# A change to a kernel

A Trainium2 kernel in raw Bass. Each change is traced through the code before it is run; then its result is given, and at the end why.

## The inputs

From the reference program:

~~~python
D_MODEL = 1024
BATCH = 1
SEQ = 512
DEPTH = 2
GRID_W = 64
CTX_LEN = 256
EPS = 1e-6
F_GROUPS = 4
F_GROUP_DIM = D_MODEL // 16
F_WIDTH = F_GROUPS * F_GROUP_DIM
M_HEADS = 4
M_HEAD_DIM = 3 * D_MODEL // 32
M_WIDTH = M_HEADS * M_HEAD_DIM
M_CHUNK = 64
K_CONV = 5
A_HEADS = 4
A_NOPE = 64
A_ROPE = 32
A_V = 3 * D_MODEL // 32
A_WIDTH = A_HEADS * A_V
Q_LORA = D_MODEL // 4
KV_LORA = D_MODEL // 8
Q_BLOCK = 128
ROPE_THETA = 10000.0
MLP_HIDDEN = 4 * D_MODEL
IN_WIDTHS = (F_WIDTH, M_WIDTH, M_WIDTH, M_WIDTH, M_WIDTH, 4 * M_HEADS, Q_LORA, KV_LORA, A_ROPE)
IN_WIDTH = F_WIDTH + 4 * M_WIDTH + 4 * M_HEADS + Q_LORA + KV_LORA + A_ROPE
MIX_WIDTH = F_WIDTH + M_WIDTH + A_WIDTH
HEAD_DIM = 64
A_Q_HEADS = 8
A_KV_HEADS = 2
B_GROUPS = ((128, 1), (512, 4), (2048, 16))
B_HEADS = 4
N_B = len(B_GROUPS)
D_FF = 4 * D_MODEL
A_Q_W = A_Q_HEADS * HEAD_DIM
A_KV_W = A_KV_HEADS * HEAD_DIM
B_W = B_HEADS * HEAD_DIM
IN_W = sum(IN_SIZES)
_drawn_inputs = setup_inputs
def setup_inputs(seed=0):
    out = dict(first_inputs(seed))
    for name, value in second_inputs(seed + 1).items():
        if name != "x":
            out[name + "_2"] = value
    return out
def setup_inputs(seed=0):
    import zlib
    import numpy as np
    out = dict(_drawn_inputs(seed))
    spreads = {}
    factors = {'g_norm1': 8.0,
     'g_norm2': 4.667,
     'g_mlstm': 8.0,
     'g_q_norm': 8.0,
     'g_kv_norm': 8.0,
     'g_final': 3.007,
     'g_mix_2': 4.308,
     'q_norm_a_2': 8.0,
     'k_norm_a_2': 8.0,
     'q_norm_b_2': 8.0,
     'k_norm_b_2': 8.0}
    for name, (base, spread) in spreads.items():
        noise = np.random.default_rng([zlib.crc32(name.encode()), seed]).standard_normal(out[name].shape)
        drawn = base * np.exp(spread * noise) if base else spread * noise
        out[name] = __import__('jax').numpy.asarray(drawn.astype(out[name].dtype))
    for name, factor in factors.items():
        out[name] = (out[name] * factor).astype(out[name].dtype)
    return out
~~~

## The kernel

This version passes the check below. Parts that the changes do not touch are left out, as marked.

~~~python
from contextlib import ExitStack, contextmanager
import concourse.bass as bass
from concourse import mybir
P = 128
D = 1024
KC = D // P
S = 512
C = 256
T_ALL = S + C
NT = S // P
NTC = T_ALL // P
EPS = 1e-6
MH, MD = 4, 96
NOPE, ROPE, AV = 64, 32, 96
FG = 64
HID = 4096
# ... lines 17 to 24 stand in the diff
PQA, PKA, PQB = 64, 65, 66
MODT = 24
MASK_COLS = 2 * 448 + 2 * P
MOD_FIRST, MOD_RING = 6, 3
MOD_EARLY, MOD_NORM, MOD_FOLD = 14, 4, 6
# ... lines 30 to 35 left out
AX = mybir.AxisListType
# ... lines 37 to 46 left out
    def next(self, key, k=1):
        self.count[key] = self.count.get(key, 0) + k
        return self._value(key)
    def now(self, key, more=0):
        return self._value(key) + more
# ... lines 52 to 69 left out
def segments(n):
    return [(0, S)] if n == S else [(0, S), (S, n)]
def program(nc, io, per_pass):
    with ExitStack() as ctx:
        def sb(name, shape, dt=F32):
            return ctx.enter_context(nc.sbuf_tensor(name, shape, dt))
        def sem(name):
            return ctx.enter_context(nc.semaphore(name))
        x = sb("x", [P, KC, T_ALL])
        h_hi = sb("h_hi", [P, KC, T_ALL], F32R)
        h_lo = sb("h_lo", [P, KC, T_ALL], F32R)
        u_hi = sb("u_hi", [P, 4, T_ALL], F32R)
        u_lo = sb("u_lo", [P, 4, T_ALL], F32R)
# ... lines 83 to 86 left out
        ident = sb("ident", [P, P])
        ones = sb("ones", [P, P])
        prm = sb("prm", [P, PCOLS])
# ... lines 90 to 94 left out
        small = sb("small", [P, 80])
        mxg = sb("mxg", [P, 32])
        pp = [ctx.enter_context(nc.psum_tensor(f"pair{i}", [P, PAIR_COLS], F32)) for i in range(4)]
        H32, U32 = h_hi[:].bitcast(F32), u_hi[:].bitcast(F32)
# ... lines 99 to 115 left out
        tile_used = sem("tile_used")
        job_act = sem("job_for_act")
        job_dve = sem("job_for_dve")
        pair_free = [sem(f"pair_free{i}") for i in range(4)]
# ... lines 120 to 123 left out
        own_pool = sem("own_pool")
        const_in = {n: sem(f"const_in_{n}") for n in ("start", "fourier", "mla", "gqa", "dilated", "prm")}
        mod_in = [sem(f"mod_in{i}") for i in range(MOD_FIRST)]
        mod_used = sem("mod_used")
        act_dve = sem("act_dve")
        act_pool = sem("act_pool")
        act_pe = sem("act_pe")
        dve_act = sem("dve_act")
        dve_pe = sem("dve_pe")
        pool_dve = sem("pool_dve")
        pool_act = sem("pool_act")
        dve_pool = sem("dve_pool")
# ... lines 136 to 139 left out
        weighted = sem("scores_weighted")
        sq_free = sem("square_free")
# ... lines 142 to 153 stand in the diff
        x_done = sem("x_chunk_final")
        h_ready = sem("h_chunk_ready")
# ... lines 156 to 219 left out
        a_cq = area(0, 2, T_ALL)
        a_ckv = area(1536, T_ALL)
        a_sq = area(2304, 2, T_ALL)
        a_acc = area(3840, T_ALL)
        a_r = area(4608, T_ALL)
# ... lines 225 to 238 stand in the diff
        b_sin = area(2 * P + S, S)
        B0 = 2 * P + 2 * S
# ... lines 241 to 264 left out
        d_y = [x[:, 2 * i:2 * i + 2, S:T_ALL] for i in range(2)]
        d_sum, d_res = x[:, 4:6, S:T_ALL], x[:, 6:8, S:T_ALL]
# ... lines 267 to 273 stand in the diff
        c_mx = small[:, 38:44]
# ... lines 275 to 298 stand in the diff
            out = []
            for kv in range(2):
                r, m = slice(64 * kv, 64 * kv + 64), slice(64 * kv, 64 * kv + 8)
                out.append(([(g_qh[r, j, :], g_kh[r, :]), (g_ql[r, j, :], g_kh[r, :]), (g_qh[r, j, :], g_kl[r, :])],
# ... lines 303 to 355 left out
        def _(sp):
# ... lines 357 to 366 left out
            for slot in range(2):
                sp.wait_ge(w_lo_done, t.next(w_lo_done))
                sp.dma_start(raw[slot][:], io["wt"][slot]).then_inc(raw_in[slot], 16)
# ... lines 370 to 377 left out
            with t.loop(n_tiles // 2 - 1, "tiles") as i:
                for slot in range(2):
                    sp.wait_ge(w_lo_done, t.next(w_lo_done))
                    sp.dma_start(raw[slot][:], io["wt"][i * 2 + (2 + slot)]).then_inc(raw_in[slot], 16)
# ... lines 382 to 384 left out
            sp.dma_start(io["out"], x[:, :, 0:S]).then_inc(out_done, 16)
            sp.wait_ge(out_done, 16)
        @block.tensor
        def _(pe):
            t = Tally(pe, "pe", per_pass)
            pe.sem_inc(tile_used, 2)
            pe.sem_inc(mod_used, MOD_FIRST)
# ... lines 392 to 397 stand in the diff
                pe.sem_inc(phase_seen, 1)
            def take_pair(p):
                pe.wait_ge(pair_free[p], t.next(pair_free[p]))
            def pair_read(p):
                pe.wait_ge(pair_free[p], t.now(pair_free[p], 1))
            def tile():
                slot = t.tile % 2
                t.tile += 1
                pe.wait_ge(w_lo_done, t.next("w_pe") + 2)
                return w_hi[slot], w_lo[slot]
            def passes(w, r):
                return ((w[0], r[0]), (w[0], r[1]), (w[1], r[0]))
            def feature_job(w, kc, rows, c0, m, width, rhs, n, p, signal, k_wait=None):
# ... lines 411 to 430 left out
            def plain_job(p, parts, signal):
                take_pair(p)
                for out, a, b, first, last in parts:
                    mm = pe.matmul(out, a, b, start=first, stop=last)
                if signal is not None:
                    mm.then_inc(signal, 1)
# ... lines 437 to 562 left out
            def mlstm(n):
# ... lines 564 to 590 left out
                for h in range(MH):
# ... lines 592 to 610 left out
                    for j in range(NTC):
# ... lines 612 to 615 left out
                        for d in range(2):
                            pe.wait_ge(weighted, t.next(weighted))
                            for lo, hi in spans(j, d, ctx_q)[0]:
                                for at in range(lo, hi, P):
                                    i = at // P
                                    col = i * 97 if i < NT else S + (i - NT) * 97
                                    first = j == i == 0 or j == i == NT
                                    mm = pe.matmul(pp[2 + d][:, col:col + 97], wgt[d][j % 2][:, at:at + P],
                                                   va[:, j, h, :], start=first, stop=j == NTC - 1,
                                                   skip_group_check=True)
                            if d == 1:
                                mm.then_inc(pv_done, 1)
# ... lines 628 to 700 stand in the diff
                    if k_wait:
                        k_wait(k)
                    for i, (a, b) in enumerate(passes(w, H)):
                        mm = pe.matmul(bank(slot), a[:, k * width + c0:k * width + c0 + P], b[:, k, 0:S],
                                       start=(k == 0 and i == 0), stop=(k == KC - 1 and i == 2))
                mm.then_inc(signal, 1)
            def bank_rope(slot, sq, qg):
                pair_read(slot)
                take_pair(2)
                pe.matmul(bank(2), b_blk, sq, start=True, stop=True).then_inc(job_act, 1)
                take_pair(3)
                pe.matmul(bank(3), b_perm, qg, start=True, stop=True).then_inc(job_dve, 1)
# ... lines 713 to 816 left out
                def maxima(n, b):
                    if n != 1:
                        pe.wait_ge(rope_done, t.next(rope_done, 2) + 2)
                    take_unit(b)
                    scores(n, b, False).then_inc(dl_scores, 1)
# ... lines 822 to 964 left out
        def _(act):
# ... lines 966 to 969 left out
            def barrier():
                act.drain().then_inc(phase, 1)
                act.wait_ge(phase, t.next(phase, 4))
                act.sem_inc(phase_seen, 1)
            def finish(ins, *signals):
                ins.then_inc(own_act, 1)
                act.wait_ge(own_act, t.next(own_act))
                for s in signals:
                    act.sem_inc(s, 1)
            def split():
                slot = t.tile % 2
                t.tile += 1
                act.wait_ge(raw_in[slot], t.next(raw_in[slot], 16))
                act.wait_ge(tile_used, t.next("split"))
                act.activation(w_hi[slot][:], raw[slot][:], ACT.Copy).then_inc(w_hi_done, 1)
            def job(last=False):
                if last:
                    act.wait_ge(tile_used, t.now("split", 1))
                else:
                    act.wait_ge(job_act, t.next(job_act))
            def rsqrt_mean(out, psum, width, p, to=act_dve):
                finish(act.activation(out, psum, ACT.Ln, bias=eps[0:out.shape[0], 0:1], scale=1.0 / width),
                       *([pair_free[p]] if p is not None else []))
                act.activation(out, out, ACT.Exp, scale=-0.5).then_inc(to, 1)
# ... lines 994 to 1098 left out
            def mlstm(n):
# ... lines 1100 to 1139 left out
                for h in range(MH):
# ... lines 1141 to 1146 left out
                    for a in range(2):
                        act.wait_ge(dve_act, t.next(dve_act))
                        lo = 0 if a or ctx_q else 258
                        act.activation(ce[a][:, lo:770], co[a][:, lo:770], ACT.Sigmoid).then_inc(act_dve, 1)
                    if h + 1 < MH:
                        project()
                    act.wait_ge(dve_act, t.next(dve_act))
# ... lines 1154 to 1159 left out
                    for j in range(NTC):
# ... lines 1161 to 1165 left out
                        for d in range(2):
                            row = 32 * d + h
                            for src, lo, hi in decay_parts(j, d, ctx_q):
                                ins = act.activation(dec[d][j % 2][:, lo:hi], src[:, lo:hi], ACT.Exp,
                                                     bias=ac[:, j, row:row + 1])
                            ins.then_inc(act_dve, 1)
                normalise()
# ... lines 1173 to 1225 stand in the diff
                        square(4 * i + c, n)
            def rope_scaled(slot, col, qg, sq):
                act.wait_ge(rope_done, t.next(rope_done))
                act.activation(qg, bank(slot), ACT.Copy, scale=prm[:, col:col + 1]).then_inc(act_pool, 1)
                act.activation(sq, bank(slot), ACT.Square).then_inc(pair_free[slot], 1)
# ... lines 1231 to 1233 left out
            def gqa():
                act.dma_start(arena[:, 0:B0], io["brope"][0]).then_inc(const_in["gqa"], 16)
# ... lines 1236 to 1239 left out
                def values(i, slot, last):
                    job(last=last)
                    src = bank(slot)[:, 0:2 * P].rearrange("p (a b) -> p a b", b=P)
                    act.activation(g_va[0][:, 2 * i:2 * i + 2, 0:64], src[:, :, 0:64], ACT.Copy)
                    act.activation(g_va[1][:, 2 * i:2 * i + 2, 64:128], src[:, :, 64:128], ACT.Copy)\
                       .then_inc(pair_free[slot], 1)
# ... lines 1246 to 1263 left out
                def sums(j):
                    act.wait_ge(st_used, t.now("st_base") + 4 * (j + 1) + 3)
                    act.activation(g_sum[0:64, :], bank(4 + 2 * (j % 2))[64:128, :], ACT.Copy)
                    act.activation(g_sum[64:128, :], bank(5 + 2 * (j % 2))[0:64, :], ACT.Copy).then_inc(act_dve, 1)
                def high(j):
                    act.wait_ge(dve_act, t.next(dve_act))
                    act.activation(u6_hi[:, j, :], g_y[j % 2], ACT.Copy).then_inc(act_dve, 1)
# ... lines 1271 to 1293 left out
                def values(i):
                    job(last=i == 1)
                    for a in range(2):
                        src = bank(i)[:, a * 256:(a + 1) * 256].rearrange("p (r h d) -> p r h d", r=2, h=2)
                        ins = act.activation(placed(0, 2 * i + a, slice(0, 2)), src, ACT.Copy)
                    ins.then_inc(pair_free[i], 1)
# ... lines 1300 to 1319 left out
                def sums():
                    act.wait_ge(dl_used, t.next(dl_used, 4) + 3)
                    act.activation(d_sum[0:64], halves(bank(6)[64:128, :]), ACT.Copy)
                    act.activation(d_sum[64:128], halves(bank(7)[0:64, :]), ACT.Copy).then_inc(act_dve, 1)
                def high(pr):
                    act.activation(halves(u6_hi[:, 4 + pr, :]), d_y[pr], ACT.Copy).then_inc(act_dve, 1)
# ... lines 1326 to 1409 left out
        def _(dve):
            t = Tally(dve, "dve", per_pass)
            dve.sem_inc(w_lo_done, 2)
# ... lines 1413 to 1419 stand in the diff
            dve.sem_inc(dl_unit_free, 1)
            dve.sem_inc(dl_out_free, 1)
            dve.sem_inc(mod_folded, MOD_RING)
            def barrier():
                dve.drain().then_inc(phase, 1)
                dve.wait_ge(phase, t.next(phase, 4))
                dve.sem_inc(phase_seen, 1)
            def finish(ins, *signals):
                ins.then_inc(own_dve, 1)
                dve.wait_ge(own_dve, t.next(own_dve))
                for s in signals:
                    dve.sem_inc(s, 1)
# ... lines 1432 to 1438 left out
            def job(last=False):
                if last:
                    dve.wait_ge(tile_used, t.now("split", 1))
                else:
                    dve.wait_ge(job_dve, t.next(job_dve))
            def heard(k=1):
                dve.wait_ge(act_dve, t.next(act_dve, k))
# ... lines 1446 to 1597 left out
            def mlstm(n):
# ... lines 1599 to 1665 left out
                for h in range(MH):
# ... lines 1667 to 1693 left out
                    for j in range(NTC):
                        job()
                        dve.wait_ge(pv_done, t.next(pv_done))
                        for d in range(2):
                            cols, _ = spans(j, d, ctx_q)
# ... lines 1699 to 1705 left out
                                finish(ins, weighted, pair_free[S_PAIR[j]], decay_free)
                    dve.wait_ge(pv_done, t.now(pv_done, 2))
# ... lines 1708 to 1769 stand in the diff
                dve.wait_ge(pool_dve, t.next(pool_dve))
                finish(dve.tensor_tensor(tm, tm, qc, ALU.add))
                heard()
                finish(dve.tensor_tensor(tm, tm, root, ALU.mult))
                finish(dve.tensor_copy(hi, source))
                finish(dve.tensor_tensor(lo, source, back, ALU.subtract), rope_done)
            def gqa():
# ... lines 1777 to 1779 left out
                def maxima(j):
                    for i in range(NT):
                        dve.wait_ge(max_scores, t.next(max_scores))
                        src = pp[2 + i % 2][:].rearrange("p (a b) -> p a b", b=S)
                        dve.tensor_reduce(g_mx[:, i, 2 * j:2 * j + 2], src, AX.X, ALU.max).then_inc(max_done, 1)
# ... lines 1785 to 1839 left out
                def by_key(n, b):
                    masked(n, b).then_inc(dl_masked, 1)
# ... lines 1842 to 1930 left out
        def _(pool):
# ... lines 1932 to 1934 left out
            def barrier():
                pool.drain().then_inc(phase, 1)
                pool.wait_ge(phase, t.next(phase, 4))
                pool.sem_inc(phase_seen, 1)
# ... lines 1939 to 1951 left out
            def mlstm(n):
# ... lines 1953 to 1960 left out
                ins.then_inc(pool_dve, 1)
                for h in range(MH):
                    pool.wait_ge(act_pool, t.next(act_pool))
                    pool.wait_ge(dve_pool, t.next(dve_pool))
                    for j in range(NTC):
# ... lines 1966 to 1968 left out
                        for d in range(2):
                            diag = spans(j, d, ctx_q)[1]
                            sign = 1 if d == 0 else -1
                            ins = pool.affine_select(out=dec[d][j % 2][:, diag:diag + P], in_=negm_b[d][:, diag:diag + P],
# ... lines 1973 to 1978 stand in the diff
                    pool.wait_ge(rope_done, t.next(rope_done))
                    pool.tensor_tensor(qc[i % 2], qg[i % 2], b_cos, ALU.mult).then_inc(pool_dve, 1)
            pool.memset(ones[:], 1.0)
            pool.memset(eps[:], EPS)
            barrier()
            for layer in range(2):
# ... lines 1985 to 1991 stand in the diff
            for layer in range(2, 4):
# ... lines 1993 to 2007 left out
def _w_tile(w, cols=None, rows=P):
    import numpy as np
    k = w.shape[0] // rows
    t = np.zeros((P, TILE), w.dtype)
    t[:rows, :k * w.shape[1]] = w.reshape(k, rows, -1).transpose(1, 0, 2).reshape(rows, -1)
    return t
# ... lines 2014 to 2021 left out
def _weights(a):
    import numpy as np
    tiles = []
    fw, mw = 256, MH * MD
    for l in range(2):
# ... lines 2027 to 2029 left out
        cq0, ckv0, kr0 = g0 + 16, g0 + 16 + 256, g0 + 16 + 256 + 128
# ... lines 2031 to 2041 left out
        for h in range(MH):
            tiles += qk[h + 1:h + 2]
            tiles.append(_w_tile(w[:, o0 + MD * h:o0 + MD * (h + 1)]))
        om = o[fw:fw + mw]
# ... lines 2046 to 2056 stand in the diff
        tiles += _mlp_tiles(a["w_up"][l], a["w_down"][l])
    for l in range(2):
        w = a["w_in_2"][l]
        heads = [np.concatenate([w[:, 64 * b:64 * b + 64] for b in (j, j + 4)], 1) for j in range(4)]
        keys, values = w[:, 512:640], w[:, 640:768]
# ... lines 2062 to 2088 left out
def _constants():
    import numpy as np
    f4 = np.float32
# ... lines 2092 to 2101 left out
    parts = []
# ... lines 2103 to 2108 left out
    row, col = np.arange(S) // 64, np.arange(S) % 64
# ... lines 2110 to 2119 left out
        (np.concatenate([np.cos(v) for v in (a16[0], a16[0], a16[1], a16[1])]),
         np.concatenate([-np.sin(a16[0]), np.sin(a16[0]), -np.sin(a16[1]), np.sin(a16[1])]),
         np.arange(64).reshape(2, 2, 16)[:, ::-1].reshape(-1)),
# ... lines 2123 to 2135 left out
    mask = np.concatenate([band[:, 64:], band, band, band[:, :192], near, comb], 1).astype(f4)
    return dict(fconst=fconst, mrope=mrope, brope=brope, mask=mask, ident=np.eye(P, dtype=f4))
B_COLS = 2 * P + 2 * S
def _pack(a):
    import numpy as np
    f4 = np.float32
    out = _constants()
    out["wt"] = _weights(a)
    def cols(v):
        return v.reshape(-1, P).T
    x = np.concatenate([a["x"][0], a["ctx"][0]], 0)
    out["xt"] = np.ascontiguousarray(x.T.reshape(KC, P, T_ALL).transpose(1, 0, 2).reshape(P, -1))
    out["gfin"] = np.ascontiguousarray(cols(a["g_final"]))
# ... lines 2149 to 2155 stand in the diff
        b, w = (a["b_mod"], a["w_mod"]) if first else (a["b_ada_2"], a["w_ada_2"])
        g1, g2 = (a["g_norm1"], a["g_norm2"]) if first else (a["g_mix_2"], a["g_mlp_2"])
# ... lines 2158 to 2163 left out
        if first:
            prm[l, :, PGQ:PGQ + 2] = cols(a["g_q_norm"][i])
            prm[l, :, PGKV] = a["g_kv_norm"][i]
            bg = a["b_gates"][i].reshape(2, 2, MH)
            for d in range(2):
                prm[l, 32 * d:32 * d + MH, PBI] = bg[d, 0]
# ... lines 2170 to 2180 stand in the diff
            for g in range(3):
                prm[l, :, PQB + 2 * g] = np.tile(a["q_norm_b_2"][i, g], 2)
                prm[l, :, PQB + 2 * g + 1] = np.tile(a["k_norm_b_2"][i, g], 2)
    out.update(prm=prm, cv=np.ascontiguousarray(cv.transpose(1, 0, 2, 3).reshape(P, -1)), modw=modw, headw=headw)
    return out
_OUT = (P, KC, S)
def build(nc, arrays, per_pass):
    io = {k: nc.dram_tensor(f"in_{k}_dram", v.shape, F32, kind="ExternalInput").ap() for k, v in arrays.items()}
    io["out"] = nc.dram_tensor("out_dram", _OUT, F32, kind="ExternalOutput").ap()
# ... lines 2190 to 2202 left out
~~~

## The check

Each version is built for the chip and then run in the instruction-level simulator with its race detector on. The run must end, and the outputs must be finite and agree with the reference within bounds. A version can fail by a data race, a semaphore race, a deadlock, NaN or inf, wrong values, a read of memory that it has not written, or a refusal by the build. The simulator fills memory that was never written with NaN and refuses most reads of bytes that still belong to an earlier tile.

## Change 1, to the kernel above

~~~diff
--- before.py
+++ after.py
@@ -17,8 +17,7 @@
 GRP = 512
 TILE = 2048
 PAIR_COLS = 1024
-QS, KS, VS = 128, 64, 96
-HEADW = 2 * QS + KS + VS
+HEADW = MH * (2 * P + NOPE + AV)
 PCOLS = 128
 NEG = -1e30
 PB, PG1, PG2, PGQ, PGKV, PBI, PBF, PCONV, PGM = 0, 48, 56, 64, 66, 67, 68, 69, 109
@@ -142,12 +141,12 @@
         rope_done = sem("rope_done")
         pv_done = sem("pv_done")
         num_free = sem("num_free")
-        bias_done = sem("softmax_bias_done")
-        probs_t = sem("probs_transposed")
-        probs_sb = sem("probs_in_sbuf")
-        o_done = sem("o_done")
-        y_done = sem("y_scaled")
-        yt_free = sem("y_transposed_free")
+        mla_ready = sem("mla_head_split")
+        mla_scores = sem("mla_scores_for_max")
+        mla_shift = sem("mla_shift_ready")
+        mla_by_key = sem("mla_scores_by_key")
+        mla_used = sem("mla_probs_used")
+        mla_y = sem("mla_output_split")
         head_w = sem("head_weights_in")
         out_done = sem("out_done")
         x_in = sem("x_in")
@@ -225,14 +224,20 @@
         a_cos = area(5376, S)
         a_sin = area(5888, S)
         a_hw = area(6400, HEADW)
-        a_qt = area(6944, T_ALL, parts=96)
-        a_kt = area(7712, T_ALL, parts=96)
-        a_t1 = area(8480, S, parts=96)
-        a_t2 = area(8992, S, parts=96)
-        a_vh = area(9504, NTC, AV)
-        a_p = [area(10080 + i * T_ALL, T_ALL) for i in range(2)]
-        a_pt = [area(11616 + i * T_ALL, T_ALL) for i in range(2)]
-        a_y = [area(13152 + i * P, P) for i in range(2)]
+        A0 = 6400 + HEADW
+        a_va = area(A0, NTC, MH, P)
+        a_p = [area(A0 + NTC * MH * P + i * T_ALL, T_ALL) for i in range(3)]
+        a_t1 = area(A0 + NTC * MH * P + 3 * T_ALL, S)
+        a_t2 = area(A0 + NTC * MH * P + 3 * T_ALL + S, S)
+        a_sum = area(A0 + NTC * MH * P + 3 * T_ALL + 2 * S, T_ALL, parts=96)
+        a_q = [a_sq[0:96, i, :] for i in range(2)]
+        a_kn = [a_r[0:64, :], a_acc[0:64, :]]
+        a_y = a_acc[0:96, :]
+        a_kr, a_ks = a_p[0], a_p[1]
+        q_hi, q_lo, q_32 = ([v[0:96, h, :] for h in range(MH)] for v in (h_hi, h_lo, H32))
+        k_hi, k_lo, k_32 = ([v[0:96, MH + h, :] for h in range(MH)] for v in (h_hi, h_lo, H32))
+        a_shift, a_sel = u_lo[0:MH, 3, :], u_hi[0:MH, 3, 0:P]
+        a_mx = mxg[:, 0:NTC * MH].rearrange("p (a b) -> p a b", b=MH)
         b_perm = area(0, P)
         b_blk = area(P, P)
         b_cos = area(2 * P, S)
@@ -267,7 +272,6 @@
         d_mx = [mxg[:, 8 * i:8 * i + 8].rearrange("p (a b) -> p a b", b=2) for i in range(3)]
         gate = [area(i * KC * S, KC, S) for i in range(2)]
         mx_f = [area(2 * KC * S + i * S, S) for i in range(4)]
-        mxc, nbc, rsc, rrc = (small[:, i * 8:(i + 1) * 8] for i in range(4))
         g_mx = mxg[:].rearrange("p (a b) -> p a b", b=8)
         cvec = small[:, 0:64].rearrange("p (a b c) -> p a b c", b=KC, c=2)
         c_den = small[:, 32:38]
@@ -275,24 +279,6 @@
         c_rd = [small[:, 44:50], small[:, 50:56]]
         c_ss = small[:, 56:62]
         c_rr = small[:, 62:68]
-        def head_units(n_q, q, k, v, scale, dv, chunks_ctx, p, pt, y):
-            out = []
-            for i in range(n_q):
-                ctx_q = i >= NT
-                keys = [(S, T_ALL)] if ctx_q else [(0, S), (S, T_ALL)]
-                lo, hi = keys[0][0], keys[-1][1]
-                out.append(dict(
-                    s=[(q[:, i * P:(i + 1) * P], k[:, a:b], a, b) for a, b in keys], lo=lo, hi=hi, scale=scale,
-                    mask=None, v=[(c, v[:, c // P, :]) for c in range(lo, hi, P)], dv=dv, p=p[i % 2], pt=pt[i % 2],
-                    y=y[i % 2], y_col=0, yt=(dv, (i % NT) * P), end=i in (NT - 1, n_q - 1)))
-            return out
-        def steps(units):
-            return range(len(units) + 4)
-        def mla_dest(h, n):
-            def dest(u):
-                a, b = (0, S) if u < NT else (S, T_ALL)
-                return pp[3][0:96, S:S + b - a], u_hi[0:96, h, a:b], U32[0:96, h, a:b], u_lo[0:96, h, a:b]
-            return dest
         def bank(b):
             return pp[b // 2][:, (b % 2) * S:(b % 2 + 1) * S]
         def gqa_halves(j):
@@ -392,6 +378,7 @@
             pe.sem_inc(pv_done, 2)
             pe.sem_inc(st_used, 3)
             pe.sem_inc(dl_used, 3)
+            pe.sem_inc(mla_used, 3)
             def barrier():
                 pe.drain().then_inc(phase, 1)
                 pe.wait_ge(phase, t.next(phase, 4))
@@ -628,73 +615,112 @@
                 turn_output()
                 pe.wait_ge(dve_pe, t.next(dve_pe))
                 out_proj(MH, MD, n, 2, 4, 512)
-            def attend(units):
-                m = len(units)
-                for k in steps(units):
-                    if k < m:
-                        u = units[k]
-                        p = k % 2
-                        take_pair(p)
-                        for a, b, lo, hi in u["s"]:
-                            mm = pe.matmul(pp[p][:, lo:hi], a, b, start=True, stop=True)
-                        mm.then_inc(job_dve, 1)
-                    if 0 <= k - 2 < m:
-                        pe.wait_ge(probs_sb, t.next(probs_sb))
-                    if 0 <= k - 1 < m:
-                        u = units[k - 1]
-                        pair_read((k - 1) % 2)
-                        for c, _ in u["v"]:
-                            mm = pe.transpose(pp[2][:, c:c + P], u["p"][:, c:c + P], ident[:])
-                        mm.then_inc(probs_t, 1)
-                    if 0 <= k - 3 < m:
-                        u = units[k - 3]
-                        pe.wait_ge(y_done, t.next(y_done))
-                        if u["yt"]:
-                            width, col = u["yt"]
-                            if col == 0:
-                                pe.wait_ge(yt_free, t.next(yt_free))
-                            mm = pe.transpose(pp[3][0:width, S + col:S + col + P], u["y"][:, 0:width], ident[:])
-                            if u["end"]:
-                                mm.then_inc(job_act, 1)
-                    if 0 <= k - 2 < m:
-                        u = units[k - 2]
-                        for i, (c, v) in enumerate(u["v"]):
-                            mm = pe.matmul(pp[3][:, 0:u["dv"]], u["pt"][:, c:c + P], v,
-                                           start=(i == 0), stop=(i == len(u["v"]) - 1))
-                        mm.then_inc(o_done, 1)
             def mla(n):
                 barrier()
                 w = tile()
                 for c in range(2):
                     feature_job(w, KC, P, c * P, P, 256, H, n, c, tile_used if c else job_act)
+                w = tile()
+                feature_job(w, KC, P, 0, P, 256, H, T_ALL, 2, job_act)
+                feature_job(w, KC, P, P, P, 256, H, T_ALL, 3, tile_used)
                 pe.wait_ge(dve_pe, t.next(dve_pe))
                 plain_job(0, [(pp[0][:, a:b], ones[:], a_acc[:, a:b], True, True) for a, b in segments(n)], job_act)
+                pair_read(2)
+                plain_job(1, [(pp[1][:, a:b], ones[:], a_ks[:, a:b], True, True) for a, b in segments(T_ALL)], job_act)
+                def queries(h, p):
+                    plain_job(p, [(pp[p][:, a:b], a_hw[:, (2 * h + k) * P:(2 * h + k + 1) * P], a_cq[:, k, a:b],
+                                   k == 0, k == 1) for k in range(2) for a, b in segments(n)], job_dve)
+                def keys(i, p):
+                    at = 2 * MH * P + i * P
+                    plain_job(p, [(pp[p][:, a:b], a_hw[:, at:at + P], a_ckv[:, a:b], True, True)
+                                  for a, b in segments(T_ALL)], job_act)
+                def values(i, p):
+                    at = 2 * MH * P + MH * NOPE
+                    plain_job(p, [(pp[p][:, a * S:a * S + MH * AV], a_ckv[:, (2 * i + a) * P:(2 * i + a + 1) * P],
+                                   a_hw[:, at:at + MH * AV], True, True) for a in range(2)], job_act)
+                def three(a, b):
+                    return ((a[0], b[0]), (a[1], b[0]), (a[0], b[1]))
+                def maxima(h):
+                    pe.wait_ge(mla_ready, t.next(mla_ready))
+                    for i in range(n // P):
+                        p = 2 + i % 2
+                        take_pair(p)
+                        for m, (q, k) in enumerate(three((q_hi[h], q_lo[h]), (k_hi[h], k_lo[h]))):
+                            for a, b in ([(0, S), (S, T_ALL)] if i < NT else [(S, T_ALL)]):
+                                mm = pe.matmul(pp[p][:, a:b], q[:, i * P:(i + 1) * P], k[:, a:b],
+                                               start=(m == 0), stop=(m == 2))
+                        mm.then_inc(mla_scores, 1)
+                def by_key(s):
+                    h, c = s // NTC, s % NTC
+                    take_pair(s % 2)
+                    cols = segments(S if c < NT else n)
+                    for m, (k, q) in enumerate(three((k_hi[h], k_lo[h]), (q_hi[h], q_lo[h]))):
+                        for a, b in cols:
+                            pe.matmul(pp[s % 2][:, a:b], k[:, c * P:(c + 1) * P], q[:, a:b], start=(m == 0), stop=False)
+                    if s == 0:
+                        pe.wait_ge(mla_shift, t.next(mla_shift))
+                    for a, b in cols:
+                        mm = pe.matmul(pp[s % 2][:, a:b], a_sel[:, h:h + 1].to_broadcast([MH, P]), a_shift[:, a:b],
+                                       start=False, stop=True)
+                    mm.then_inc(mla_by_key, 1)
+                def outputs(s):
+                    h, c = s // NTC, s % NTC
+                    p = 2 + h % 2
+                    pair_read(s % 2)
+                    if c == 0:
+                        take_pair(p)
+                    for a, b in segments(S if c < NT else n):
+                        mm = pe.matmul(pp[p][:, a:b], a_va[:, c, h, :], a_p[s % 3][:, a:b],
+                                       start=(c == (NT if a else 0)), stop=(c == NTC - 1))
+                    mm.then_inc(mla_used, 1)
+                pe.wait_ge(head_w, t.next(head_w, 16))
+                pe.wait_ge(dve_pe, t.next(dve_pe))
+                queries(0, 0)
+                pe.wait_ge(dve_pe, t.next(dve_pe))
+                keys(0, 1)
+                queries(1, 0)
+                maxima(0)
+                keys(1, 1)
+                queries(2, 0)
+                maxima(1)
+                queries(3, 1)
+                maxima(2)
+                values(0, 0)
+                values(1, 1)
+                values(2, 0)
+                maxima(3)
+                pair_read(2)
+                pair_read(3)
+                take_pair(2)
+                for i in range(n // P):
+                    mm = pe.transpose(pp[2][0:MH, i * P:(i + 1) * P], a_mx[:, i, :], ident[:])
+                mm.then_inc(job_act, 1)
+                for s in range(MH * NTC + 1):
+                    if s < MH * NTC:
+                        by_key(s)
+                    if s:
+                        outputs(s - 1)
                 w = tile()
-                feature_job(w, KC, P, 0, P, 128, H, T_ALL, 1, tile_used)
-                pair_read(1)
-                plain_job(0, [(pp[0][:, a:b], ones[:], a_sq[:, 0, a:b], True, True) for a, b in segments(T_ALL)],
-                          job_act)
+                def part(c, heads):
+                    for h in heads:
+                        for i, (a, b) in enumerate(passes(w, U)):
+                            for lo, hi in segments(n):
+                                mm = pe.matmul(pp[c][:, lo:hi], a[0:96, h * 512 + c * P:h * 512 + (c + 1) * P],
+                                               b[0:96, h, lo:hi], start=(h == 0 and i == 0),
+                                               stop=(h == MH - 1 and i == 2))
+                    return mm
+                pe.wait_ge(mla_y, t.next(mla_y, 3))
+                for c in range(3):
+                    take_pair(c)
+                    part(c, range(3))
+                pe.wait_ge(mla_y, t.next(mla_y))
+                for c in range(3):
+                    part(c, (3,)).then_inc(job_dve, 1)
+                take_pair(3)
+                part(3, range(MH)).then_inc(tile_used, 1)
                 w = tile()
-                feature_job(w, KC, P, 0, P, 128, H, T_ALL, 1, tile_used)
-                pe.wait_ge(dve_pe, t.next(dve_pe))
-                for h in range(MH):
-                    pe.wait_ge(head_w, t.next(head_w, 16))
-                    plain_job(0, [(pp[0][:, a:b], a_hw[:, k * QS:(k + 1) * QS], a_cq[:, k, a:b], k == 0, k == 1)
-                                  for k in range(2) for a, b in segments(n)], job_dve)
-                    plain_job(1, [(pp[1][0:64, a:b], a_hw[:, 2 * QS:2 * QS + KS], a_ckv[:, a:b], True, True)
-                                  for a, b in segments(T_ALL)], job_act)
-                    take_pair(0)
-                    for i in range(NTC):
-                        at = i * AV if i < 3 else S + (i - 3) * AV
-                        mm = pe.matmul(pp[0][:, at:at + AV], a_ckv[:, i * P:(i + 1) * P],
-                                       a_hw[:, 2 * QS + KS:HEADW], start=True, stop=True)
-                    mm.then_inc(job_act, 1)
-                    pair_read(0)
-                    pair_read(1)
-                    pe.wait_ge(dve_pe, t.next(dve_pe))
-                    attend(head_units(n // P, a_qt, a_kt, a_vh, 96 ** -0.5, AV, True, a_p, a_pt, a_y))
-                pe.wait_ge(yt_free, t.now(yt_free, 1))
-                out_proj(MH, 96, n, 2, 4, 512)
+                for c in range(4):
+                    feature_job(w, MH, 96, c * P, P, 512, U, n, c, tile_used if c == 3 else job_dve)
             def bank_product(w, c0, width, slot, signal, k_wait=None):
                 take_pair(slot)
                 for k in range(KC):
@@ -1173,53 +1199,70 @@
                 output(MH - 1)
                 split()
                 split()
-            def attend(units, dest):
-                m = len(units)
-                for k in steps(units):
-                    if 0 <= k - 4 < m and units[k - 4]["end"]:
-                        job()
-                        psum, hi, _, _ = dest(k - 4)
-                        act.activation(hi, psum, ACT.Copy).then_inc(act_dve, 1)
-                    if k < m:
-                        u = units[k]
-                        act.wait_ge(bias_done, t.next(bias_done))
-                        src = pp[k % 2] if u["mask"] is None else u["p"]
-                        act.activation(u["p"][:, u["lo"]:u["hi"]], src[:, u["lo"]:u["hi"]], ACT.Exp,
-                                       bias=nbc[:, k % 8:k % 8 + 1], scale=u["scale"],
-                                       accum_out=rsc[:, k % 8:k % 8 + 1]).then_inc(pair_free[k % 2], 1)
-                    if 0 <= k - 1 < m:
-                        u = units[k - 1]
-                        act.wait_ge(probs_t, t.next(probs_t))
-                        act.activation(u["pt"][:, u["lo"]:u["hi"]], pp[2][:, u["lo"]:u["hi"]], ACT.Copy)\
-                           .then_inc(probs_sb, 1)
             def mla(n, layer):
                 barrier()
                 act.dma_start(arena[:, 5376:6400], io["mrope"]).then_inc(const_in["mla"], 16)
-                act.dma_start(a_hw, io["headw"][layer * MH]).then_inc(head_w, 16)
+                act.dma_start(a_hw, io["headw"][layer]).then_inc(head_w, 16)
+                act.activation(a_sel, ident[0:MH, :], ACT.Copy)
                 split()
                 for c in range(2):
                     job(last=c == 1)
                     finish(act.activation(a_cq[:, c, 0:n], pp[c][:, 0:n], ACT.Copy), pair_free[c])
                     act.activation(a_sq[:, c, 0:n], a_cq[:, c, 0:n], ACT.Square).then_inc(act_dve, 1)
+                split()
+                job()
+                finish(act.activation(a_ckv, pp[2][:, 0:T_ALL], ACT.Copy))
+                act.activation(a_ks, a_ckv, ACT.Square).then_inc(pair_free[2], 1)
                 job()
                 rsqrt_mean(a_r[:, 0:n], pp[0][:, 0:n], 256, 0)
-                split()
-                job(last=True)
-                finish(act.activation(a_ckv, pp[1][:, 0:T_ALL], ACT.Copy))
-                act.activation(a_sq[:, 0, :], a_ckv, ACT.Square).then_inc(pair_free[1], 1)
                 job()
-                rsqrt_mean(a_acc, pp[0][:, 0:T_ALL], 128, 0)
-                split()
-                for h in range(MH):
+                rsqrt_mean(a_ks, pp[1][:, 0:T_ALL], 128, 1)
+                def keys():
                     job()
-                    act.activation(a_kt[0:64, :], pp[1][0:64, 0:T_ALL], ACT.Copy).then_inc(pair_free[1], 1)
+                    act.activation(a_kn[0], pp[1][0:64, 0:T_ALL], ACT.Copy)
+                    finish(act.activation(a_kn[1], pp[1][64:128, 0:T_ALL], ACT.Copy), pair_free[1], act_dve)
+                def high_q(h):
+                    act.wait_ge(dve_act, t.next(dve_act))
+                    act.activation(q_hi[h][:, 0:n], a_q[h % 2][:, 0:n], ACT.Copy).then_inc(act_dve, 1)
+                def values(i, p):
                     job()
-                    act.activation(a_vh[:, 0:3, :].rearrange("p a b -> p (a b)"), pp[0][:, 0:288], ACT.Copy)
-                    act.activation(a_vh[:, 3:6, :].rearrange("p a b -> p (a b)"), pp[0][:, S:S + 288], ACT.Copy)\
-                       .then_inc(pair_free[0], 1)
-                    if h + 1 < MH:
-                        act.dma_start(a_hw, io["headw"][layer * MH + h + 1]).then_inc(head_w, 16)
-                    attend(head_units(n // P, a_qt, a_kt, a_vh, 96 ** -0.5, AV, True, a_p, a_pt, a_y), mla_dest(h, n))
+                    src = pp[p][:].rearrange("p (a b) -> p a b", b=S)[:, :, 0:MH * AV]
+                    act.activation(a_va[:, 2 * i:2 * i + 2, :, 0:AV], src.rearrange("p a (h d) -> p a h d", h=MH), ACT.Copy)\
+                       .then_inc(pair_free[p], 1)
+                def sums(h):
+                    act.wait_ge(mla_used, t.now("mla_base") + NTC * (h + 1) + 3)
+                    for i in range(3):
+                        ins = act.activation(a_sum[32 * i:32 * i + 32, 0:n], pp[2 + h % 2][96:128, 0:n], ACT.Copy)
+                    ins.then_inc(act_dve, 1)
+                def high(h):
+                    act.wait_ge(dve_act, t.next(dve_act))
+                    act.activation(u_hi[0:96, h, 0:n], a_y[:, 0:n], ACT.Copy).then_inc(act_dve, 1)
+                keys()
+                high_q(0)
+                act.wait_ge(dve_act, t.next(dve_act))
+                high_q(1)
+                keys()
+                high_q(2)
+                high_q(3)
+                values(0, 0)
+                values(1, 1)
+                values(2, 0)
+                job()
+                finish(act.activation(a_shift[:, 0:n], pp[2][0:MH, 0:n], ACT.Copy, scale=-1.0), pair_free[2], mla_shift)
+                for s in range(MH * NTC):
+                    h, c = s // NTC, s % NTC
+                    act.wait_ge(mla_by_key, t.next(mla_by_key))
+                    act.wait_ge(mla_used, t.next(mla_used))
+                    k = S if c < NT else n
+                    act.activation(a_p[s % 3][:, 0:k], pp[s % 2][:, 0:k], ACT.Exp, scale=96 ** -0.5)\
+                       .then_inc(pair_free[s % 2], 1)
+                    if c == 0 and h:
+                        sums(h - 1)
+                    if c == 4 and h:
+                        high(h - 1)
+                sums(MH - 1)
+                high(MH - 1)
+                t.next("mla_base", MH * NTC)
                 for i in range(2):
                     split()
                     for c in range(4):
@@ -1413,7 +1456,6 @@
             dve.sem_inc(sq_free, 2)
             dve.sem_inc(decay_free, 2)
             dve.sem_inc(num_free, 1)
-            dve.sem_inc(yt_free, 1)
             dve.sem_inc(rope_done, 2)
             dve.sem_inc(max_done, 2)
             dve.sem_inc(st_free, 2)
@@ -1708,62 +1750,80 @@
                 normalise(MH - 1)
                 output(MH - 1)
                 out_proj(n, 2, 4)
-            def attend(units, dest):
-                m = len(units)
-                for k in steps(units):
-                    if 0 <= k - 4 < m and units[k - 4]["end"]:
-                        heard()
-                        psum, _, hi32, lo = dest(k - 4)
-                        dve.tensor_tensor(lo, psum, hi32, ALU.subtract).then_inc(yt_free, 1)
-                    if k < m:
-                        u = units[k]
-                        c = k % 8
-                        job()
-                        lo, hi = u["lo"], u["hi"]
-                        src = pp[k % 2]
-                        if u["mask"] is not None:
-                            src = u["p"]
-                            finish(dve.tensor_tensor(src[:, lo:hi], pp[k % 2][:, lo:hi], u["mask"], ALU.add))
-                        finish(dve.tensor_reduce(mxc[:, c:c + 1], src[:, lo:hi], AX.X, ALU.max))
-                        dve.tensor_scalar(nbc[:, c:c + 1], mxc[:, c:c + 1], -u["scale"], None, ALU.mult)\
-                           .then_inc(bias_done, 1)
-                    if 0 <= k - 2 < m:
-                        u = units[k - 2]
-                        c = (k - 2) % 8
-                        finish(dve.reciprocal(rrc[:, c:c + 1], rsc[:, c:c + 1]))
-                        dve.wait_ge(o_done, t.next(o_done))
-                        dve.tensor_scalar(u["y"][:, u["y_col"]:u["y_col"] + u["dv"]], pp[3][:, 0:u["dv"]],
-                                          rrc[:, c:c + 1], None, ALU.mult).then_inc(y_done, 1)
             def mla(n):
                 barrier()
                 split()
                 heard(2)
                 dve.tensor_tensor(a_acc[:, 0:n], a_sq[:, 0, 0:n], a_sq[:, 1, 0:n], ALU.add).then_inc(dve_pe, 1)
-                heard()
-                for c in range(2):
-                    dve.scalar_tensor_tensor(a_cq[:, c, 0:n], a_cq[:, c, 0:n], prm[:, PGQ + c:PGQ + c + 1],
-                                             a_r[:, 0:n], ALU.mult, ALU.mult)
-                split()
-                heard()
-                dve.scalar_tensor_tensor(a_ckv, a_ckv, prm[:, PGKV:PGKV + 1], a_acc, ALU.mult, ALU.mult)
                 split()
                 R, X = slice(64, 96), slice(96, 128)
                 job(last=True)
                 dve.wait_ge(const_in["mla"], t.next("mla", 16))
-                dve.tensor_copy(a_kt[R, S:T_ALL], pp[1][R, S:T_ALL])
-                dve.tensor_tensor(a_t1[R, :], pp[1][R, 0:S], a_cos[R, :], ALU.mult)
-                finish(dve.tensor_tensor(a_t2[R, :], pp[1][X, 0:S], a_sin[X, :], ALU.mult), pair_free[1])
-                dve.tensor_tensor(a_kt[R, 0:S], a_t1[R, :], a_t2[R, :], ALU.add).then_inc(dve_pe, 1)
+                dve.tensor_copy(a_kr[R, S:T_ALL], pp[3][R, S:T_ALL])
+                dve.tensor_tensor(a_t1[R, :], pp[3][R, 0:S], a_cos[R, :], ALU.mult)
+                finish(dve.tensor_tensor(a_t2[R, :], pp[3][X, 0:S], a_sin[X, :], ALU.mult), pair_free[3])
+                finish(dve.tensor_tensor(a_kr[R, 0:S], a_t1[R, :], a_t2[R, :], ALU.add), dve_pool)
+                heard()
+                for c in range(2):
+                    ins = dve.scalar_tensor_tensor(a_cq[:, c, 0:n], a_cq[:, c, 0:n], prm[:, PGQ + c:PGQ + c + 1],
+                                                   a_r[:, 0:n], ALU.mult, ALU.mult)
+                ins.then_inc(dve_pe, 1)
+                heard()
+                finish(dve.scalar_tensor_tensor(a_ckv, a_ckv, prm[:, PGKV:PGKV + 1], a_ks, ALU.mult, ALU.mult), dve_pe)
+                def queries(h, p):
+                    job()
+                    q = a_q[h % 2]
+                    dve.tensor_tensor(a_t1[R, :], pp[p][R, 0:S], a_cos[R, :], ALU.mult)
+                    finish(dve.tensor_tensor(a_t2[R, :], pp[p][X, 0:S], a_sin[X, :], ALU.mult))
+                    dve.tensor_copy(q[0:64, 0:S], pp[p][0:64, 0:S])
+                    if n > S:
+                        dve.tensor_copy(q[:, S:n], pp[p][0:96, S:n])
+                    finish(dve.tensor_tensor(q[R, 0:S], a_t1[R, :], a_t2[R, :], ALU.add), pair_free[p], dve_act)
+                def low_q(h):
+                    heard()
+                    finish(dve.tensor_tensor(q_lo[h][:, 0:n], a_q[h % 2][:, 0:n], q_32[h][:, 0:n], ALU.subtract), mla_ready)
+                def keys(i):
+                    heard()
+                    for e in range(2):
+                        h = 2 * i + e
+                        finish(dve.tensor_copy(k_hi[h][0:64], a_kn[e]))
+                        ins = dve.tensor_tensor(k_lo[h][0:64], a_kn[e], k_32[h][0:64], ALU.subtract)
+                    finish(ins, *([] if i else [dve_act]))
+                def maxima(h):
+                    for i in range(n // P):
+                        dve.wait_ge(mla_scores, t.next(mla_scores))
+                        lo = 0 if i < NT else S
+                        dve.tensor_reduce(a_mx[:, i, h:h + 1], pp[2 + i % 2][:, lo:T_ALL], AX.X, ALU.max)\
+                           .then_inc(pair_free[2 + i % 2], 1)
+                queries(0, 0)
+                keys(0)
+                dve.wait_ge(pool_dve, t.next(pool_dve))
+                low_q(0)
+                queries(1, 0)
+                low_q(1)
+                maxima(0)
+                keys(1)
+                queries(2, 0)
+                low_q(2)
+                maxima(1)
+                queries(3, 1)
+                low_q(3)
+                maxima(2)
+                maxima(3)
                 for h in range(MH):
-                    job()
-                    dve.tensor_tensor(a_t1[R, :], pp[0][R, 0:S], a_cos[R, :], ALU.mult)
-                    finish(dve.tensor_tensor(a_t2[R, :], pp[0][X, 0:S], a_sin[X, :], ALU.mult))
-                    dve.tensor_copy(a_qt[0:64, 0:S], pp[0][0:64, 0:S])
-                    if n > S:
-                        dve.tensor_copy(a_qt[:, S:n], pp[0][0:96, S:n])
-                    finish(dve.tensor_tensor(a_qt[R, 0:S], a_t1[R, :], a_t2[R, :], ALU.add), pair_free[0], dve_pe)
-                    attend(head_units(n // P, a_qt, a_kt, a_vh, 96 ** -0.5, AV, True, a_p, a_pt, a_y), mla_dest(h, n))
-                out_proj(n, 2, 4, squares=True)
+                    heard()
+                    finish(dve.reciprocal(a_sum[:, 0:n], a_sum[:, 0:n]))
+                    finish(dve.tensor_tensor(a_y[:, 0:n], pp[2 + h % 2][0:96, 0:n], a_sum[:, 0:n], ALU.mult),
+                           pair_free[2 + h % 2], dve_act)
+                    heard()
+                    finish(dve.tensor_tensor(u_lo[0:96, h, 0:n], a_y[:, 0:n], U32[0:96, h, 0:n], ALU.subtract), mla_y)
+                j = 0
+                for _ in range(2):
+                    split()
+                    for c in range(4):
+                        job(last=c == 3)
+                        residual(j, n, c, 0, True)
+                        j += 1
             def bank_rope(tm, qc, root, hi, lo, source, back):
                 job()
                 finish(dve.tensor_tensor(tm, bank(3), b_sin, ALU.mult), pair_free[3])
@@ -1973,6 +2033,18 @@
                                                      compare_op=ALU.is_ge, fill=NEG, base=0, pattern=[[sign, P]],
                                                      channel_multiplier=-sign)
                         ins.then_inc(pool_act, 1)
+            def mla():
+                barrier()
+                R = slice(64, 96)
+                pool.memset(a_va[:, :, :, AV:P], 1.0).then_inc(own_pool, 1)
+                pool.wait_ge(dve_pool, t.next(dve_pool))
+                for h in range(MH):
+                    pool.wait_ge(own_pool, t.next(own_pool))
+                    pool.tensor_copy(k_hi[h][R], a_kr[R, :]).then_inc(own_pool, 1)
+                for h in range(MH):
+                    pool.wait_ge(own_pool, t.next(own_pool))
+                    ins = pool.tensor_tensor(k_lo[h][R], a_kr[R, :], k_32[h][R], ALU.subtract)
+                    ins.then_inc(own_pool if h < MH - 1 else pool_dve, 1)
             def rope_cos(count, qg, qc):
                 for i in range(count):
                     pool.wait_ge(act_pool, t.next(act_pool))
@@ -1985,7 +2057,7 @@
                 n = T_ALL if layer == 0 else S
                 norm(T_ALL)
                 mlstm(n)
-                barrier()
+                mla()
                 norm(n)
                 mlp(n, layer)
             barrier()
@@ -2046,11 +2118,10 @@
         for c in range(2):
             tiles.append(_w_tile(om[:, c * 512:(c + 1) * 512], rows=MD))
         tiles.append(_w_tile(w[:, cq0:cq0 + 256]))
-        tiles.append(_w_tile(w[:, ckv0:ckv0 + 128]))
         kr = np.zeros((D, 128), w.dtype)
         kr[:, 64:96] = w[:, kr0:kr0 + 32]
         kr[:, 96:128] = w[:, kr0:kr0 + 32][:, _swap32()]
-        tiles.append(_w_tile(kr))
+        tiles.append(_w_tile(np.concatenate([w[:, ckv0:ckv0 + 128], kr], 1)))
         oa = o[fw + mw:]
         for c in range(2):
             tiles.append(_w_tile(oa[:, c * 512:(c + 1) * 512], rows=AV))
@@ -2149,7 +2220,7 @@
     prm = np.zeros((4, P, PCOLS), f4)
     cv = np.zeros((4, P, KC, 2), f4)
     modw = np.zeros((4 * MODT, P, KC * 256), f4)
-    headw = np.zeros((2 * MH, P, HEADW), f4)
+    headw = np.zeros((2, P, HEADW), f4)
     for l in range(4):
         first = l < 2
         i = l % 2
@@ -2170,11 +2241,13 @@
                 prm[l, 32 * d:32 * d + MH, PBF] = bg[d, 1]
             prm[l, 0:MD, PCONV:PCONV + 40] = a["conv_qk"][i].reshape(5, 8, MD).transpose(2, 1, 0).reshape(MD, 40)
             prm[l, 0:MD, PGM:PGM + MH] = a["g_mlstm"][i].reshape(MH, MD).T
+            parts, ukv = [], a["w_ukv"][i].reshape(P, MH, NOPE + AV)
             for h in range(MH):
                 uq = a["w_uq"][i][:, 96 * h:96 * (h + 1)]
                 uq = np.concatenate([uq, uq[:, 64:][:, _swap32()]], 1)
-                ukv = a["w_ukv"][i][:, 160 * h:160 * (h + 1)]
-                headw[l * MH + h] = np.concatenate([uq[0:P], uq[P:], ukv], 1)
+                parts += [uq[0:P], uq[P:]]
+            parts += [ukv[:, :, :NOPE].reshape(P, -1), ukv[:, :, NOPE:].reshape(P, -1)]
+            headw[l] = np.concatenate(parts, 1)
         else:
             prm[l, :, PQA] = np.tile(a["q_norm_a_2"][i], 2)
             prm[l, :, PKA] = np.tile(a["k_norm_a_2"][i], 2)
~~~

### Trace

1. The hunks, in order.
 - Constants: `HEADW` becomes 4*(256+64+96) = 1664.
 - Semaphores: six old ones go; `mla_ready`, `mla_scores`, `mla_shift`, `mla_by_key`, `mla_used`, `mla_y` come in.
 - Arena: new `a_va`, three `a_p`, `a_t1`, `a_t2`, `a_sum`. Aliases over `a_sq`, `a_r`, `a_acc`, `h_hi`/`h_lo`, `u_hi`/`u_lo` chunk 3 and `mxg`.
 - `head_units`, `attend` and their helpers are removed.
 - PE: `mla_used` starts at 3; `mla` is rewritten over pairs 0 to 3.
 - ACT, DVE: `mla` rewritten; the `yt_free` seed goes.
 - Pool: a new `mla` replaces one `barrier()`.
 - Host: the ckv and kr tiles merge; `headw` is packed once per layer.

2. Space. `a_hw` spans 6400..8064 and `a_va` takes 6*4*128 = 3072, to 11136. Three `a_p` reach 13440, `a_t1`/`a_t2` 14464, and `a_sum` 15232. The old top was 13408. The arena's declaration is left out, so the total cannot be formed and no failure is shown.

3. Host packing. A head contributes two 128-column blocks, so `(2*h+k)*P` picks the right one. Nope columns follow at 1024, 64 per head, so `keys(i)` yields head 2i in rows 0:64 and head 2i+1 in rows 64:128, as `a_kn[e]` with `h = 2 * i + e` expects. Values start at 1280 and end at 1664. The merged tile has width 256, with kr at column 128; `feature_job(w, KC, P, P, P, 256, ...)` matches. This packing agrees.

4. Tiles. PE calls `tile()` four times: cq, ckv/kr and two output tiles. ACT splits 1+1+2 and DVE 1+1+2. Two layers drop two tiles, so parity in `n_tiles // 2 - 1` is kept. `job(last=True)` compares with `t.now("split", 1)` as before, one split after the tile in question; `_value` is in left-out lines, and the relation of splits to tile is unchanged. Each tile still raises `tile_used` once.

5. Does anything overwrite H while PE reads it? Pool writes `k_hi[h][R]`, in `h_hi` chunks 4 to 7, after `dve_pool`. DVE raises that after `job(last=True)` for pair 3, the last feature job on H. The Trainium skill states that matmuls complete in program order, so all H reads are over. DVE `keys` and ACT `high_q` follow later jobs. Closed by that `dve_pool` chain.

6. `act_dve`, up to the output tiles: ACT gives 2 squares, 2 rsqrt, 2 `keys`, 4 `high_q`, 4 `sums`, 4 `high` = 18. DVE hears 2+1+1+2+4+8 = 18, in the same order. `dve_act`: DVE gives query 0, keys 0, queries 1, 2, 3, then four y, 9 in all. ACT takes query 0, the bare wait for keys 0, queries 1, 2, 3, then four `high`. `dve_pe` is 3 against 3, and `head_w` 16 against 16.

7. Can `a_kn` be overwritten early? `a_kn[0]` is `a_r`, which DVE reads to scale `a_cq`. PE issues `keys(0, 1)` only after both `dve_pe` waits, so the reads have ended. The second ACT `keys()` lies behind the bare `dve_act` wait, raised after DVE consumed `keys(0)`. `a_q[0]` is rewritten by query 2 after `low_q(0)`, which heard `high_q(0)`.

8. Pool. `own_pool` rises: memset 1, four copies 2 to 5, three subtractions 6 to 8. The waits are 1 to 8, then `pool_dve`. Every subtraction sees all copies complete. The memset of `a_va[..., 96:128]` is complete before `pool_dve`; DVE waits for that before the first `mla_ready`, so PE sees both the ones and the rotary rows. ACT writes columns 0:96 only, disjoint bytes. Pool touches SBUF alone.

9. Key rows 0:64 for heads 2 and 3: DVE `keys(1)` finishes before `low_q(2)` raises `mla_ready` the third time, and PE `maxima(2)` waits for the third. For heads 0 and 1, `keys(0)` precedes `low_q(0)`. No early read.

10. Pairs in the preparation. Pair 0: queries 0, 1, 2 (DVE frees), then values 0 and 2 (ACT frees). Pair 1: keys 0, keys 1 (ACT), query 3 (DVE), values 1 (ACT). `maxima` fills 2 and 3 alternately, n=768 giving three each and n=512 two each. Might DVE and PE cross? PE order is q1, max0, keys1, q2, max1, q3, max2, values, max3. DVE order is q1, low1, max0, keys1, q2, low2, max1, q3, low3, max2, max3. PE `max1` needs two `mla_ready`, already given, and `q2` is sent before it, so DVE reaches `maxima(1)`. ACT reaches `values(0, 0)` after `high_q(3)`, whose input is query 3, sent before `max2`. No cycle is found.

11. `job_act` order on PE: cq0, ckv, two norm sums, keys 0, keys 1, values three times, transpose. ACT consumes exactly that.

12. Maxima and shift. `a_mx` is 24 of `mxg`'s 32 columns. `pair_read(2)` and `pair_read(3)` wait for the last reductions before the transposes. Each transpose writes 4 rows by 128 columns inside one bank. Column h of the identity rows, broadcast, selects row h of `a_shift`. Rounding of the shift is common to every key of a query and cancels in the quotient. PE waits `mla_shift` at s=0, after ACT wrote both `a_sel` and `a_shift`.

13. Main loop. s=0: ACT needs `mla_used` 1 with 3 seeded. s=3 needs 4, so output 0 is over before `a_p[0]` is reused. s=23 needs 24, so output 20 is over. `sums(0)` at s=6 needs 9, six outputs; PE issues `outputs(5)` after `by_key(6)`, whose pair 0 was freed by exp 4. No deadlock. `mla_base` advances 24 per layer.

14. Accumulation starts at c=0 for columns 0:512 and at c=4 for 512:768, and stops at c=5. With start in separate banks, one group does not clear the other's bits, as the Trainium skill's PSUM page describes (bits cleared per bank and quadrant). Context queries see keys 4 and 5 only, as in the old unit. Head 2 reuses pair 2 once DVE's y(0) freed it.

15. `a_sum` gets rows 96:128, all holding the sum, three times; `high(h-1)` waits for y before the next `sums`. `high(3)` overwrites `a_sel` in `u_hi` chunk 3: `sums(3)` has waited for all 24 outputs, which follow the last `by_key`. `u_lo` chunk 3 is overwritten later still.

16. Output product. `mla_y` 3 allows heads 0 to 2, and the fourth adds head 3. Starts are on h=0 only, and each pair keeps its own banks. The splits come after `high(3)` and after the last `mla_y`, neither of which needs PE's `tile()`. `residual`'s arguments are in left-out lines.

17. Weighing: no printed line yields a fault. The riskiest new access is Pool's and DVE's overwriting of `h_hi` as keys, closed by `job(last=True)` before `dve_pool`. What remains is the unseen arena width, `residual`, and Pool writes of F32R. The forecast is that the check is passed.

Verdict before the run: it passes the check (chance of passing: 82 in 100).

### Result

The version passed the check. It also gave the right result on a Trainium2 chip.

## Why change 1 passed

A near version failed with a data race:

~~~text
RaceCondition: Serialization hazard (Pool instruction with Q7 core 4 writing SBUF partitions 64-79 then Pool instruction with Q7 core 0 writing SBUF partitions 64-79): the earlier instruction is Pool instruction #63 and engine Pool is only synchronized with Pool instructions through #62 when the current instruction issues; two Q7 cores both reading, or both writing, the same 16 SBUF partitions at the same time can corrupt data and hang the Pool engine (seen on trn2 hardware). Make the Pool engine wait for the earlier instruction's completion before it issues the current one.
Earlier instruction:
[cut]
~~~

From that version to this one:

~~~diff
--- before.py
+++ after.py
@@ -2036,13 +2036,14 @@
             def mla():
                 barrier()
-                pool.memset(a_va[:, :, :, AV:P], 1.0)
                 R = slice(64, 96)
+                pool.memset(a_va[:, :, :, AV:P], 1.0).then_inc(own_pool, 1)
                 pool.wait_ge(dve_pool, t.next(dve_pool))
                 for h in range(MH):
+                    pool.wait_ge(own_pool, t.next(own_pool))
                     pool.tensor_copy(k_hi[h][R], a_kr[R, :]).then_inc(own_pool, 1)
-                pool.wait_ge(own_pool, t.next(own_pool, MH))
                 for h in range(MH):
+                    pool.wait_ge(own_pool, t.next(own_pool))
                     ins = pool.tensor_tensor(k_lo[h][R], a_kr[R, :], k_32[h][R], ALU.subtract)
-                ins.then_inc(pool_dve, 1)
+                    ins.then_inc(own_pool if h < MH - 1 else pool_dve, 1)
             def rope_cos(count, qg, qc):
                 for i in range(count):
~~~

The easiest place to break was Pool's first step from `pool.memset(a_va[:, :, :, AV:P], 1.0)` to `pool.tensor_copy(k_hi[h][R], a_kr[R, :])`. The bytes are disjoint, but the core assignment is not. The memset starts at partition 0, so Q7 core 4 writes partitions 64-79. The copy starts at 64, since `R = slice(64, 96)`, so core 0 writes 64-79.

The near version had only the `dve_pool` wait between them, which says nothing about the memset. Its first `own_pool` wait came after all four copies. The message names exactly this core pair and partition range, with #63 unfinished; #63 is likely the memset and the later one the first copy.

Here the memset carries `.then_inc(own_pool, 1)`, and `pool.wait_ge(own_pool, t.next(own_pool))` precedes the first copy, which closes it. All eight later Pool instructions start at partition 64 and share one mapping, so that first wait is the one this message concerns.

The rule for two cores writing the same 16 partitions comes from the message. The Trainium skill's "GPSIMD Engine Reference" supplies the ground: consecutive Pool instructions are no barrier between cores. Its own warning covers a read of another core's write.

The trace in hindsight. The forecast was right. Step 8 decided it: it recounted `own_pool` correctly, 1 for the memset, 2 to 5 for the copies, 6 to 8 for three subtractions, against waits 1 to 8. It used those waits for data visibility only (its disjoint bytes are ACT's against the memset's), and did not ask whether two Q7 cores could be on the same partitions. Step 17 ranked the reuse of `h_hi` as riskiest instead; that reuse is closed as step 5 says. Steps 2, 4, 16 and 17 left the arena width, `_value` or `residual` to left-out lines. The result settles those for this version, along with the doubt about Pool writing F32R; the passing run names no second fault.

To carry over. When a change adds consecutive Pool compute instructions whose operands start at different partitions, count the Q7 cores from each start and check for a wait on the earlier one's completion wherever two cores meet on the same 16 partitions, even if the bytes are disjoint.
